# A change to a kernel

A Trainium2 kernel in raw Bass. Each change is traced through the code before it is run; then its result is given, and at the end why.

## The inputs

From the reference program:

~~~python
D_MODEL = 1024
BATCH = 1
SEQ = 1024
DEPTH = 2
DEC_BATCH = 8
DEC_SEQ = 8
PAST_LEN = 1024
PAGE_SIZE = 128
N_A_LAYERS = DEPTH // 2
N_B_LAYERS = DEPTH - N_A_LAYERS
N_HEADS = 16
HEAD_DIM = D_MODEL // N_HEADS
CONV_WIDTH = 3
D_FF = -(-8 * D_MODEL // (3 * 256)) * 256
PLE_DIM = 256
Q_BLOCK = 128
EPS = 1e-6
FORGET_BIAS_INIT = 3.0
kernel_name = "yoco_shortconv_forgetting_attn_step"
_drawn_inputs = setup_inputs
def setup_inputs(seed: int = 0) -> dict:
    key = jax.random.key(seed)
    ks = jax.random.split(key, 28)
    n_pages = PAST_LEN // PAGE_SIZE
    n_used = DEC_BATCH * n_pages
    n_pool = n_used + n_used // 4
    def nrm(k, shape, scale):
        return jax.random.normal(k, shape, jnp.float32) * scale
    return {
        'x_prompt': nrm(ks[0], (BATCH, SEQ, D_MODEL), 1.0),
        'x_sample': nrm(ks[1], (DEC_BATCH, DEC_SEQ, D_MODEL), 1.0),
        'state_conv': nrm(ks[2], (N_A_LAYERS, DEC_BATCH, CONV_WIDTH - 1, D_MODEL), 1.0),
        'cache_k': nrm(ks[3], (n_pool, PAGE_SIZE, N_HEADS, HEAD_DIM), 1.0),
        'cache_v': nrm(ks[4], (n_pool, PAGE_SIZE, N_HEADS, HEAD_DIM), 1.0),
        'cache_logf': jax.nn.log_sigmoid(FORGET_BIAS_INIT + nrm(ks[5], (n_pool, PAGE_SIZE, N_HEADS), 1.0)),
        'page_table': jax.random.permutation(ks[6], n_pool)[:n_used].reshape(DEC_BATCH, n_pages).astype(jnp.int32),
        'p_prompt': nrm(ks[7], (DEPTH, BATCH, SEQ, PLE_DIM), 1.0),
        'p_sample': nrm(ks[8], (DEPTH, DEC_BATCH, DEC_SEQ, PLE_DIM), 1.0),
        'norm_g': 1.0 + nrm(ks[9], (DEPTH, 4, D_MODEL), 0.02),
        'w_in': nrm(ks[10], (N_A_LAYERS, D_MODEL, 3 * D_MODEL), D_MODEL ** -0.5),
        'w_conv': nrm(ks[11], (N_A_LAYERS, CONV_WIDTH, D_MODEL), CONV_WIDTH ** -0.5),
        'w_out': nrm(ks[12], (N_A_LAYERS, D_MODEL, D_MODEL), D_MODEL ** -0.5),
        'g_kv': 1.0 + nrm(ks[13], (D_MODEL,), 0.02),
        'w_k': nrm(ks[14], (D_MODEL, D_MODEL), D_MODEL ** -0.5),
        'w_v': nrm(ks[15], (D_MODEL, D_MODEL), D_MODEL ** -0.5),
        'w_f': nrm(ks[16], (D_MODEL, N_HEADS), D_MODEL ** -0.5),
        'b_f': FORGET_BIAS_INIT + nrm(ks[17], (N_HEADS,), 0.1),
        'w_q': nrm(ks[18], (N_B_LAYERS, D_MODEL, D_MODEL), D_MODEL ** -0.5),
        'w_o': nrm(ks[19], (N_B_LAYERS, D_MODEL, D_MODEL), D_MODEL ** -0.5),
        'w_gate': nrm(ks[20], (DEPTH, D_MODEL, D_FF), D_MODEL ** -0.5),
        'w_up': nrm(ks[21], (DEPTH, D_MODEL, D_FF), D_MODEL ** -0.5),
        'w_down': nrm(ks[22], (DEPTH, D_FF, D_MODEL), D_FF ** -0.5),
        'w_ple': nrm(ks[23], (DEPTH, PLE_DIM, D_MODEL), PLE_DIM ** -0.5),
        'w_ple_gate': nrm(ks[24], (DEPTH, D_MODEL, D_MODEL), D_MODEL ** -0.5),
    }
def setup_inputs(seed=0):
    import zlib
    import numpy as np
    out = dict(_drawn_inputs(seed))
    spreads = {}
    factors = {'g_kv': 2.74}
    for name, (base, spread) in spreads.items():
        noise = np.random.default_rng([zlib.crc32(name.encode()), seed]).standard_normal(out[name].shape)
        drawn = base * np.exp(spread * noise) if base else spread * noise
        out[name] = __import__('jax').numpy.asarray(drawn.astype(out[name].dtype))
    for name, factor in factors.items():
        out[name] = (out[name] * factor).astype(out[name].dtype)
    return out
~~~

## The kernel

This version passes the check below. Parts that the changes do not touch are left out, as marked.

~~~python
from contextlib import ExitStack
import concourse.bass as bass
from concourse import mybir
F32 = mybir.dt.float32
F32R = mybir.dt.float32r
I32 = mybir.dt.int32
ALU = mybir.AluOpType
ACT = mybir.ActivationFunctionType
AX_X = mybir.AxisListType.X
ds = bass.ds
P = 128
D = 1024
C = D // P
SEQ = 1024
NB, NQ = 8, 8
NS = NB * NQ
T = SEQ + NS
# ... lines 18 to 25 left out
NT = len(TILES)
# ... lines 27 to 31 left out
SLAB0, BLK0 = {}, {}
_s = _b = 0
for _name, _ns, _nb in STAGES:
    SLAB0[_name], BLK0[_name] = _s, _b
# ... lines 36 to 41 left out
POST = [("post", 0), ("post", 1), ("post", 2)]
STEP0 = {"n_in": 0, "n_ffn0": 3, "n_kv": 6, "n_ffn1": 9}
XS0 = {"in": 0, "ffn0": 3, "pg0": 6, "kvq": 9, "o": 12, "ffn1": 15, "pg1": 18}
# ... lines 45 to 51 left out
A_H, A_XH, A_XL, A_Y, A_G = (B0 + i * REG for i in range(5))
# ... lines 53 to 57 left out
def trunk(nc, ins, outs):
# ... lines 59 to 68 left out
    xs_hi = sb("xs_hi", [P, C, T], F32R, A_XH)
    xs_lo = sb("xs_lo", [P, C, T], F32R, A_XL)
# ... lines 71 to 98 left out
    pT_hi = sb("pT_hi", [P, 2, T], F32R, A_G)
    pT_lo = sb("pT_lo", [P, 2, T], F32R, A_G + 8704)
    wp_hi = sb("wp_hi", [P, 2, 1024], F32R, A_G + 17408)
# ... lines 102 to 179 left out
    with ExitStack() as ctx:
        psum = ctx.enter_context(nc.psum_tensor("psum", [P, 8, 512], F32))
        def sem(name):
            return ctx.enter_context(nc.semaphore(name))
        def acc(b, t):
            return psum[:, 3 * (b % 2) + t, 0:TILES[t][1]]
# ... lines 186 to 189 left out
        acc_ready = sem("acc_ready")
# ... lines 191 to 202 left out
        h_ready = sem("h_ready")
        xs_hi_ready, xs_ready = sem("xs_hi_ready"), sem("xs_ready")
# ... lines 205 to 299 left out
        def _(sp):
# ... lines 301 to 350 left out
            sp.wait_ge(acc_ready, NT * (BLK0["v"] + 8))
# ... lines 352 to 357 left out
            for g in range(H):
# ... lines 359 to 363 left out
                if g == 2:
                    sp.wait_ge(acc_free, ACCS + NT * (BLK0["v"] + 8))
# ... lines 366 to 388 left out
        def _(pool):
# ... lines 390 to 436 left out
            def ffn(layer):
                pool.wait_ge(h_dve, 6 * layer + 6)
                pool.memset(y[:, :, :], 0.0).then_inc(y_zero, 1)
                pool.wait_ge(acc_ready, NT * (BLK0[f"pp{layer}"] - C))
# ... lines 441 to 453 left out
            pool.wait_ge(acc_free, ACCS + NT * (BLK0["k"] + 8))
# ... lines 455 to 468 left out
            pool.wait_ge(acc_ready, NT * (BLK0["v"] + 8))
            def load_head(g):
# ... lines 471 to 475 left out
                for half in range(2):
                    part = slice(DH * half, DH * half + DH)
# ... lines 478 to 556 left out
        def _(act_e):
# ... lines 558 to 573 left out
            def hi_run(n, count, gain=None):
                for j in range(n, n + count):
                    hi(j, gain)
            def block_squares(name, src, m, done, count):
                act_e.wait_ge(done, count)
# ... lines 579 to 583 left out
            def norm(name, seq, xs0, raw_split=False):
                s0, pending = STEP0[name], None
                for k, (kind, t) in enumerate(seq):
                    s = s0 + k
                    t0, n = TILES[t]
                    if kind == "post" or name == "n_kv":
                        act_e.wait_ge(post_sum, 3 * PQ[name] + t + 1)
                    else:
                        if name in HR0:
                            act_e.wait_ge(h_ready, HR0[name] + t + 1)
                        for j in range(4):
                            q = SQ0[name] + 4 * t + j
                            act_e.wait_ge(sq_used, q + 1)
                            A(sqp[q % 2][:, :, 0:n], h[:, 2 * j:2 * j + 2, t0:t0 + n], ACT.Square)\
                                .then_inc(sq_ready, 1)
                        act_e.wait_ge(sq_used, 2 + SQ0[name] + 4 * t + 4)
                    A(psum[:, 6 + s % 2, 0:n], psum[:, 6 + s % 2, 0:n], ACT.Sqrt, bias=eps_c[:, :], scale=1.0 / D)\
                        .then_inc(std_ready, 1)
                    if pending is not None:
                        pending()
                        pending = None
                    if kind == "pre":
                        def pending(s=s, t=t, t0=t0, n=n):
                            act_e.wait_ge(rb_used, s + 1)
                            A(xs_hi[:, :, t0:t0 + n], xn[t % 2][:, :, 0:n], ACT.Copy).then_inc(xs_hi_ready, 1)
                    elif raw_split:
                        def pending(t=t, t0=t0, n=n):
                            act_e.wait_ge(h_ready, HR0[name] + t + 1)
                            A(xs_hi[:, :, t0:t0 + n], h[:, :, t0:t0 + n], ACT.Copy).then_inc(xs_hi_ready, 1)
                if pending is not None:
                    pending()
            def joint(name, y_, squares, post_row, pre_row, ffn_slab):
                b, n0, b0 = JOINT[name], SLAB0[name], BLK0[name]
                def take(m, t):
                    t0, n = TILES[t]
                    act_e.wait_ge(acc_ready, ready(b0 + m, t))
# ... lines 620 to 622 left out
                    A(dst[:, t0:t0 + n], acc(b0 + m, t), ACT.Square).then_inc(tile_squared, 1)
                    A(y_[:, m, t0:t0 + n], acc(b0 + m, t), ACT.Copy, scale=vecT[:, m, post_row:post_row + 1])\
                        .then_inc(acc_free, 1)
                def high(t, half):
                    t0, n = TILES[t]
                    act_e.wait_ge(h_dve, 6 * b + 2 * t + half + 1)
                    for c in range(4 * half, 4 * half + 4):
                        ins = A(xs_hi[:, c, t0:t0 + n], h[:, c, t0:t0 + n], ACT.Copy,
# ... lines 631 to 697 left out
            norm("n_in", PRE, XS0["in"])
# ... lines 699 to 711 left out
            def ffn(layer):
                name = f"ffn{layer}"
                n0, b0 = SLAB0[name], BLK0[name]
# ... lines 715 to 733 left out
                def down(n, i=None, squares=False):
# ... lines 735 to 737 left out
                    else:
                        for m in range(C):
                            block_squares(f"n_ffn{layer}", y, m, acc_free, ACCS + NT * (b0 + 124 + m + 1))
# ... lines 741 to 748 left out
            def ple(layer):
                for tb, (t0, n) in enumerate(TOKB):
                    q = layer * NTB + tb
                    act_e.wait_ge(p_tr, q + 1)
                    A(pT_hi[:, :, t0:t0 + n], psum[:, tb % 6, 0:2 * P].rearrange("p (c t) -> p c t", c=2)[:, :, 0:n],
                      ACT.Copy).then_inc(p_hi_ready, 1)
                for u in range(2):
                    n = SLAB0[f"pp{layer}"] + u
                    act_e.wait_ge(raw_landed[n % RAWS], 16 * (n // RAWS + 1))
                    A(wp_hi[:, u, :], raw[n % RAWS][:, :], ACT.Copy).then_inc(hi_ready, 1)
                hi_run(SLAB0[f"pg{layer}"], 1)
                norm(f"n_ffn{layer}", POST, XS0[f"pg{layer}"], raw_split=True)
                n0, b0 = SLAB0[f"pg{layer}"], BLK0[f"pg{layer}"]
                def split_hi(t):
                    t0, n = TILES[t]
                    act_e.wait_ge(ple_added, NT * (C - 1) + t + 1)
                    A(xs_hi[:, :, t0:t0 + n], h[:, :, t0:t0 + n], ACT.Copy).then_inc(xs_hi_ready, 1)
                for m in range(C):
# ... lines 767 to 769 left out
                    for t, (t0, n) in enumerate(TILES):
                        q = (layer * C + m) * NT + t
                        act_e.wait_ge(acc_ready, NT * (b0 + 2 * m + 1) + t + 1)
                        if q >= NT:
                            act_e.wait_ge(ple_added, q + 1 - NT)
                        A(act[:, t0:t0 + n], acc(b0 + 2 * m + 1, t), ACT.Sigmoid).then_inc(ple_sig, 1)
# ... lines 776 to 785 left out
            norm("n_kv", POST, XS0["kvq"])
# ... lines 787 to 807 left out
            act_e.wait_ge(acc_free, ACCS + NT * (BLK0["v"] + 8))
# ... lines 809 to 848 left out
            def page_half(pg, count):
                act_e.wait_ge(st_ready, count)
# ... lines 851 to 858 left out
            def sample_probT(b, count):
                act_e.wait_ge(spv_done, b * (NPG + 1) + NPG + 1)
                act_e.wait_ge(st_ready, count + 1)
                A(sprobT[:, 0:4, :], psum[:, 4, :].rearrange("p (c t) -> p c t", c=4), ACT.Copy).then_inc(st_act, 1)
                act_e.wait_ge(st_ready, count + 3)
# ... lines 864 to 869 left out
            def next_in(b, count):
                act_e.wait_ge(st_ready, count + 1)
# ... lines 872 to 874 left out
                for pg in range(4):
                    page_half(pg, count + (3 + 2 * pg))
# ... lines 877 to 900 left out
            for t, (t0, n) in enumerate(TILES):
                A(xs_hi[:, :, t0:t0 + n], qo[:, :, t0:t0 + n], ACT.Copy).then_inc(xs_hi_ready, 1)
# ... lines 903 to 909 left out
        def _(dve):
# ... lines 911 to 913 left out
            def lo(n, gain=None, i=None, per=0):
# ... lines 915 to 919 left out
                else:
                    for c in range(C):
                        k = slice(c * P, (c + 1) * P)
# ... lines 923 to 925 left out
            def lo_run(n, count, gain=None):
                for j in range(n, n + count):
                    lo(j, gain)
            def tile_ready(blk, t, last=False, two=False, second=0):
                dve.wait_ge(acc_ready, ready(blk, t, two, second))
                if last:
                    dve.sem_inc(slab_used, 1)
            def norm(name, seq, ysrc, post_row, pre_row, xs0, raw_split=False):
                s0, pending = STEP0[name], None
                for k, (kind, t) in enumerate(seq):
                    s = s0 + k
                    t0, n = TILES[t]
                    rb = psum[:, 6 + s % 2, 0:n]
                    dve.wait_ge(std_ready, s + 1)
                    V.reciprocal(rb, rb).then_inc(rb_ready, 1)
                    if kind == "pre" and t == 2:
                        dve.wait_ge(xs_ready, xs0 + 1)
                    dve.wait_ge(rb_ready, s + 1)
                    for c in range(C):
                        if kind == "post":
                            ins = V.scalar_tensor_tensor(ysrc[:, c, t0:t0 + n], ysrc[:, c, t0:t0 + n],
                                                         vecT[:, c, post_row:post_row + 1], rb, ALU.mult, ALU.mult)
                        elif pre_row is not None:
                            ins = V.scalar_tensor_tensor(xn[t % 2][:, c, 0:n], h[:, c, t0:t0 + n],
                                                         vecT[:, c, pre_row:pre_row + 1], rb, ALU.mult, ALU.mult)
                        else:
                            ins = V.tensor_tensor(xn[t % 2][:, c, 0:n], h[:, c, t0:t0 + n], rb, ALU.mult)
                    ins.then_inc(rb_used, 1)
                    if kind == "post":
                        dve.wait_ge(rb_used, s + 1)
                        V.tensor_tensor(h[:, :, t0:t0 + n], h[:, :, t0:t0 + n], ysrc[:, :, t0:t0 + n], ALU.add)\
                            .then_inc(h_ready, 1)
                    if pending is not None:
                        pending()
                        pending = None
                    if kind == "pre" or raw_split:
                        src = xn[t % 2][:, :, 0:n] if kind == "pre" else h[:, :, t0:t0 + n]
                        def pending(t=t, t0=t0, n=n, src=src):
                            dve.wait_ge(xs_hi_ready, xs0 + t + 1)
                            V.tensor_tensor(xs_lo[:, :, t0:t0 + n], src, xs_hi[:, :, t0:t0 + n].bitcast(F32),
                                            ALU.subtract).then_inc(xs_ready, 1)
                if pending is not None:
                    pending()
# ... lines 969 to 997 left out
            norm("n_in", PRE, None, None, ROW_G + 0, XS0["in"])
            V.memset(cup[:, 0:2], 0.0).then_inc(conv_step, 1)
            with dve.Fori(0, C // 2) as i:
                for u in range(2):
# ... lines 1002 to 1013 left out
                    for part, dst in enumerate((bgate, zconv)):
                        lo(3 * u + part + 1, None, i, 6)
                        for t, (t0, n) in enumerate(TILES):
                            tile_ready(blk + part, t, t == NT - 1)
                            copy(f(dst[:, mm, t0:t0 + n]), acc(3 * u + part, t)).then_inc(acc_free, 1)
# ... lines 1019 to 1021 left out
                    for t, (t0, n) in enumerate(TILES):
                        tile_ready(blk + 2, t, t == NT - 1)
                        np_ = min(t0 + n, SEQ) - t0
                        ins = V.tensor_tensor(cup[:, 2 + t0:2 + t0 + np_], f(zconv[:, mm, t0:t0 + np_]),
                                              acc(3 * u + 2, t)[:, 0:np_], ALU.mult)
                        if np_ < n:
                            step(ins)
                            ins = V.tensor_tensor(cup_s[:, :, 2:], f(zconv[:, mm, SEQ:T]).rearrange("p (b t) -> p b t", b=NB),
                                                  acc(3 * u + 2, t)[:, np_:n].rearrange("p (b t) -> p b t", b=NB), ALU.mult)
# ... lines 1031 to 1059 left out
            def plain(name, dst, gain_next, scale=None, gain=None, squares=None, after=None, skip=0,
                      scale_of=None):
                n0, b0 = SLAB0[name], BLK0[name]
                for m in range(C):
# ... lines 1064 to 1069 left out
                    for t, (t0, n) in enumerate(TILES):
# ... lines 1071 to 1073 left out
                        if scale is None:
                            V.tensor_copy(dst[:, m, t0:t0 + n], acc(b0 + m, t)).then_inc(acc_free, 1)
                        else:
                            V.scalar_tensor_tensor(dst[:, m, t0:t0 + n], acc(b0 + m, t), scale, rbB[:, t0:t0 + n],
# ... lines 1078 to 1088 left out
            def joint(name, y_, squares, pre_row, xs0):
                b, n0, b0 = JOINT[name], SLAB0[name], BLK0[name]
# ... lines 1091 to 1097 left out
                def scaled(t, half):
                    t0, n = TILES[t]
                    k = slice(4 * half, 4 * half + 4)
# ... lines 1101 to 1104 left out
                def added(t, half):
                    t0, n = TILES[t]
                    k = slice(4 * half, 4 * half + 4)
                    dve.wait_ge(y_scaled, 6 * b + 2 * t + half + 1)
                    V.tensor_tensor(h[:, k, t0:t0 + n], h[:, k, t0:t0 + n], y_[:, k, t0:t0 + n], ALU.add).then_inc(h_dve, 1)
                def low(t):
                    t0, n = TILES[t]
                    dve.wait_ge(xs_hi_ready, xs0 + t + 1)
                    for c in range(C):
                        ins = V.scalar_tensor_tensor(xs_lo[:, c, t0:t0 + n], h[:, c, t0:t0 + n],
                                                     vecT[:, c, pre_row:pre_row + 1],
                                                     xs_hi[:, c, t0:t0 + n].bitcast(F32), ALU.mult, ALU.subtract)
# ... lines 1117 to 1146 left out
            joint("out", y_mix, psq, ROW_G + 2, XS0["ffn0"])
            def ffn(layer):
                name = f"ffn{layer}"
                n0, b0, c0 = SLAB0[name], BLK0[name], layer * 22
                def gate_up(slab, blk, chunk, par, i=None, first=False):
                    for j in range(2):
                        two = first and j == 0
                        if not first:
                            lo(slab + 2 * j + 1, None, i, 12)
                        for t, (t0, n) in enumerate(TILES):
                            if two:
                                if t == 1:
                                    tile_ready(blk, 2, True, True)
                                    lo(slab + 2)
# ... lines 1161 to 1164 left out
                            V.tensor_tensor(act[:, t0:t0 + n], acc(2 * j, t), rbB[:, t0:t0 + n], ALU.mult)\
# ... lines 1166 to 1176 left out
                        if two:
                            lo(slab + 3)
                        else:
                            lo(slab + 2 * j + 2, None, i, 12)
                        dve.wait_ge(acc_free, blk * NT + (ACCS + (2 * j + 1) * NT))
                        for t in range(NT + 1):
                            if t < NT:
# ... lines 1184 to 1186 left out
                                V.tensor_tensor(act[:, t0:t0 + n], act[:, t0:t0 + n], acc(2 * j + 1, t), ALU.mult)\
# ... lines 1188 to 1196 left out
                def down(slab, blk, i=None, squares=None):
                    for s in range(2):
                        if s == 0:
                            lo(slab + 1, None, i, 12)
                        elif not squares:
                            lo(slab + 2, None, i, 12)
                        if s == 0:
                            dve.wait_ge(acc_free, blk * NT + ACCS)
                        for m in range(4):
                            for t, (t0, n) in enumerate(TILES):
                                tile_ready(blk + 4 * s + m, t, m == 3 and t == NT - 1)
                                yy = y[:, 4 * s + m, t0:t0 + n]
                                V.tensor_tensor(yy, yy, acc(m, t), ALU.add).then_inc(acc_free, 1)
# ... lines 1210 to 1220 left out
                down(n0 + 64, b0 + 124, None, f"n_ffn{layer}")
            def ple(layer):
                for tb, (t0, n) in enumerate(TOKB):
                    dve.wait_ge(p_hi_ready, layer * NTB + tb + 1)
                    V.tensor_tensor(pT_lo[:, :, t0:t0 + n],
                                    psum[:, tb % 6, 0:2 * P].rearrange("p (c t) -> p c t", c=2)[:, :, 0:n],
                                    pT_hi[:, :, t0:t0 + n].bitcast(F32), ALU.subtract).then_inc(p_ready, 1)
                for u in range(2):
                    n = SLAB0[f"pp{layer}"] + u
                    dve.wait_ge(hi_ready, n + 1)
                    V.tensor_tensor(wp_lo[:, u, :], raw[n % RAWS][:, :], wp_hi[:, u, :].bitcast(F32), ALU.subtract)\
# ... lines 1232 to 1235 left out
                dve.wait_ge(acc_free, ACCS + NT * BLK0[f"pg{layer}"])
                norm(f"n_ffn{layer}", POST, y, ROW_G + 4 * layer + 3, None, XS0[f"pg{layer}"], raw_split=True)
                n0, b0 = SLAB0[f"pg{layer}"], BLK0[f"pg{layer}"]
                def split_lo(t):
                    t0, n = TILES[t]
                    dve.wait_ge(ple_added, NT * (C - 1) + t + 1)
                    dve.wait_ge(xs_hi_ready, XS0["kvq"] + t + 1)
                    V.tensor_tensor(xs_lo[:, :, t0:t0 + n], h[:, :, t0:t0 + n], xs_hi[:, :, t0:t0 + n].bitcast(F32),
                                    ALU.subtract).then_inc(xs_ready, 1)
                for m in range(C):
                    if n0 + m + 1 < SLABS:
                        lo_run(n0 + m + 1, 1, ROW_KV if n0 + m + 1 == SLAB0["k"] else None)
                    for t, (t0, n) in enumerate(TILES):
# ... lines 1249 to 1252 left out
                        V.tensor_tensor(act[:, t0:t0 + n], act[:, t0:t0 + n], acc(b0 + 2 * m, t), ALU.mult)\
# ... lines 1254 to 1364 left out
            def page_half(pg, count):
                dve.wait_ge(st_ready, count)
# ... lines 1367 to 1384 left out
                V.tensor_tensor(sstat[:, 5:6], sstat[:, 3:4], sstat[:, 4:5], ALU.add).then_inc(sp_step, 1)
                dve.wait_ge(sp_step, b * 4 + 3)
                V.reciprocal(sstat[:, 6:7], sstat[:, 5:6]).then_inc(sp_step, 1)
            def sample_out(b, count):
                dve.wait_ge(spv_done, b * (NPG + 1) + NPG + 1)
                dve.wait_ge(st_ready, count + 2)
                V.tensor_copy(sprobT[:, 4:8, :], psum[:, 5, :].rearrange("p (c t) -> p c t", c=4)).then_inc(st_dve, 1)
                dve.wait_ge(spv_done, b * (NPG + 1) + 2 * (NPG + 1))
                V.tensor_scalar(o_rows[:, :], psum[:, 7, 0:2 * P], sstat[:, 6:7], None, ALU.mult).then_inc(so_rows, 1)
            def out_back(b):
                dve.wait_ge(so_tr, b + 1)
                cols = ds(b * NQ + SEQ, NQ)
                for i in range(2):
                    copy(qo_pairs(DH, P, i, cols), po_pairs(DH, P, i)).then_inc(so_taken, 1)
            def next_in(b, par, count, act_count, dve_count):
                dve.wait_ge(st_ready, count + 2)
                if not (isinstance(b, int) and b == 0):
                    dve.wait_ge(cum_ready, b)
                V.tensor_copy(lf_pageT[:, 512:1024], psum[0:H, 5, :]).then_inc(st_dve, 1)
                for pg in range(4):
                    page_half(pg, count + (4 + 2 * pg))
                    if pg == 0:
                        dve.wait_ge(st_act, act_count + 2)
                        dve.wait_ge(st_dve, dve_count + 2)
                        V.tensor_tensor_scan(cum[:, :], one16[:, :].broadcast_to([H, NK]), lf_pageT[:, :], 0.0,
                                             ALU.mult, ALU.add).then_inc(cum_ready, 1)
                    elif pg == 1:
                        dve.wait_ge(cum_ready, b + 1)
                        V.tensor_scalar(cum_new[par][:, :], fsum_new[:, :], cum[:, NK - 1:NK], None, ALU.add)\
                            .then_inc(fb_ready, 1)
                    if pg == 0 and not (isinstance(b, int) and b < 2):
                        out_back(b - 2)
            def sequence(b, par, first, last):
                n0 = st_before(b)[0]
                for pg in range(4, 8):
                    page_half(pg, n0 + (2 * (pg - 4) + 2))
                    if pg == 4 and not first:
                        sample_max(b - 1, 1 - par)
                    elif pg == 6 and not first:
                        row_sums(b - 1)
                if not last:
                    queries(b + 1, 1 - par)
                if not first:
                    sample_out(b - 1, n0 + 8)
                if not last:
                    next_in(b + 1, 1 - par, *st_mid(b, first))
            dve.wait_ge(qbd_zero, 2)
            queries(0, 0)
            next_in(0, 0, 3, 2, 1)
            sequence(0, 0, True, False)
            with dve.Fori(0, NB // 2 - 1) as i:
                sequence(i * 2 + 1, 1, False, False)
                sequence(i * 2 + 2, 0, False, False)
            sequence(NB - 1, 1, False, True)
            out_back(NB - 2)
            sample_max(NB - 1, 1)
            row_sums(NB - 1)
            sample_out(NB - 1, 21 * NB)
            lo_run(SLAB0["o"], 1)
            out_back(NB - 1)
            for t, (t0, n) in enumerate(TILES):
                dve.wait_ge(xs_hi_ready, XS0["o"] + t + 1)
                if t == 0:
                    dve.wait_ge(so_taken, 4 * NB)
                V.tensor_tensor(xs_lo[:, :, t0:t0 + n], qo[:, :, t0:t0 + n], xs_hi[:, :, t0:t0 + n].bitcast(F32),
                                ALU.subtract).then_inc(xs_ready, 1)
            joint("o", y, psq_att, ROW_G + 6, XS0["ffn1"])
            ffn(1)
            ple(1)
            dve.wait_ge(ple_added, 2 * C * NT)
            for tb in range(NTB):
                row(TR_Y, tb)
        @block.tensor
        def _(pe):
            M = nc.tensor.matmul
            def three(out, wh, wl, xh, xl, first, last):
                M(out, wh, xh, start=first, stop=False)
                M(out, wh, xl, start=False, stop=False)
                return M(out, wl, xh, start=False, stop=last)
            def slab(n, i=None, per=0):
# ... lines 1465 to 1471 stand in the diff
                    for c in range(C):
# ... lines 1473 to 1478 stand in the diff
                        wh, _ = weights(sl, slice(c * P, (c + 1) * P))
                        ins = M(out, wh, xl[:, c, t0:t0 + n], start=False, stop=c == C - 1)
                    ins.then_inc(acc_ready, 1)
            def block8(blk, par, sl, xh, xl, xs0=None, after_tile=None):
                for t, (t0, n) in enumerate(TILES):
                    pe.wait_ge(acc_free, blk * NT + (t + 1))
                    if xs0 is not None:
                        tile_in_parts([(acc(par, t), sl)], xh, xl, xs0, t)
                    else:
                        for c in range(C):
                            wh, wl = weights(sl, slice(c * P, (c + 1) * P))
                            ins = three(acc(par, t), wh, wl, xh[:, c, t0:t0 + n], xl[:, c, t0:t0 + n],
                                        c == 0, c == C - 1)
                        ins.then_inc(acc_ready, 1)
                    if after_tile:
                        after_tile(par, t)
            def transposes_in(tr0, src_of):
                for tb, (t0, n) in enumerate(TOKB):
                    g = tr0 + tb
                    if g >= 3:
                        pe.wait_ge(tr_act, g - 2)
                        pe.wait_ge(tr_dve, g - 2)
                    for half in range(2):
                        for c in range(4):
                            ins = src_of(tb, t0, n, half, c, 2 * (g % 3) + half)
                        ins.then_inc(tr_ready, 1)
            def norm(name, seq, take=None):
                all_ones = ones[:, 0:1].broadcast_to([P, P])
                for k, (kind, t) in enumerate(seq):
                    if take is not None and k not in take:
                        continue
                    s = STEP0[name] + k
                    t0, n = TILES[t]
                    if s >= 2:
                        pe.wait_ge(rb_used, s - 1)
                    out = psum[:, 6 + s % 2, 0:n]
                    if kind == "post" or name == "n_kv":
                        pe.wait_ge(psq_added, 7 * PQ[name] + 7)
                        M(out, all_ones, SSUM[name][:, t0:t0 + n], start=True, stop=True).then_inc(post_sum, 1)
                        continue
                    for j in range(4):
                        q = SQ0[name] + 4 * t + j
                        pe.wait_ge(sq_ready, q + 1)
                        M(out, all_ones, sqp[q % 2][:, 0, 0:n], start=j == 0, stop=False)
                        M(out, all_ones, sqp[q % 2][:, 1, 0:n], start=False, stop=j == 3).then_inc(sq_used, 1)
            pe.sem_inc(sq_used, 2)
            pe.wait_ge(consts, 4)
            def x_in(tb, t0, n, half, c, bank):
                src = x_nat[:, tb, :] if tb < 8 else xs_nat[:, :]
                if half == 0 and c == 0:
                    pe.wait_ge(x_landed[tb], 16)
                f0 = (4 * half + c) * P
                return nc.tensor.transpose(psum[:, bank, c * P:c * P + n], src[:, f0:f0 + P], ident[0:n, 0:n])
            transposes_in(TR_X, x_in)
            pe.wait_ge(vec_landed, 64)
            for c in range(C):
                ins = nc.tensor.transpose(psum[:, 6, c * NVEC:(c + 1) * NVEC], vec_nat[:, c * P:(c + 1) * P],
                                          ident[0:NVEC, 0:NVEC])
            ins.then_inc(vec_tr, 1)
            pe.wait_ge(vec_done, 1)
            pe.wait_ge(tr_act, NTB)
            pe.wait_ge(tr_dve, NTB)
            norm("n_in", PRE)
            with pe.Fori(0, C // 2) as i:
                for u in range(6):
                    slab(u, i, 6)
                    block8(i * 6 + u, u, u, xs_hi, xs_lo, XS0["in"])
            def plain(name, xh, xl, xs0=None, after=None, start=0, stop=C, after_tile=None):
                for m in range(start, stop):
                    slab(SLAB0[name] + m)
                    block8(BLK0[name] + m, m, SLAB0[name] + m, xh, xl, xs0, after_tile)
                    if after:
                        after(m)
            slab(SLAB0["out"])
            pe.wait_ge(mix_ready, C - 1)
            for t, (t0, n) in enumerate(TILES):
                pe.wait_ge(acc_free, BLK0["out"] * NT + (t + 1))
                for c in range(C - 1):
                    wh, wl = weights(SLAB0["out"], slice(c * P, (c + 1) * P))
                    three(acc(0, t), wh, wl, mix_hi[:, c, t0:t0 + n], mix_lo[:, c, t0:t0 + n],
                          c == 0, False)
            pe.wait_ge(mix_ready, C)
            for t, (t0, n) in enumerate(TILES):
                wh, wl = weights(SLAB0["out"], slice((C - 1) * P, C * P))
                three(acc(0, t), wh, wl, mix_hi[:, C - 1, t0:t0 + n], mix_lo[:, C - 1, t0:t0 + n],
                      False, True).then_inc(acc_ready, 1)
# ... lines 1565 to 1569 left out
            def token_sums(q, src):
# ... lines 1571 to 1573 left out
                for j, off in enumerate(tok_blocks(t)):
                    c = tok_col(q, j)
                    ins = M(psum[:, 6, c:c + 1], src[:, off:off + P], ones[:, 0:1], start=True, stop=True)
# ... lines 1577 to 1583 left out
            def token_rows(q):
# ... lines 1585 to 1590 left out
                for j, off in enumerate(tok_blocks(q % NT)):
                    c = tok_col(q, j)
                    ins = M(psum[:, 7, off:off + P], tok_inv[:, c:c + 1].broadcast_to([P, P]), ident[:, :],
                            start=True, stop=True)
                ins.then_inc(row_ready, 1)
            def last_block(name, xh, xl):
                b, blk, n = JOINT[name], BLK0[name] + 7, SLAB0[name] + 7
                slab(n)
                for t, (t0, nn) in enumerate(TILES):
                    pe.wait_ge(acc_free, blk * NT + t + 1)
                    for c in range(C):
# ... lines 1602 to 1605 left out
                        wh, wl = weights(n, slice(c * P, (c + 1) * P))
                        ins = three(acc(blk, t), wh, wl, xh[:, c, t0:t0 + nn], xl[:, c, t0:t0 + nn], c == 0, c == C - 1)
                    ins.then_inc(acc_ready, 1)
            def first_pair(layer):
                name = f"ffn{layer}"
                n, blk, xs0, q = SLAB0[name], BLK0[name], XS0[name], 6 * layer
                def high(u, t, half):
                    t0, nn = TILES[t]
                    for c in range(4 * half, 4 * half + 4):
                        wh, wl = weights(n + u, slice(c * P, (c + 1) * P))
                        M(acc(blk + u, t), wh, xs_hi[:, c, t0:t0 + nn], start=c == 0, stop=False)
                        M(acc(blk + u, t), wl, xs_hi[:, c, t0:t0 + nn], start=False, stop=False)
                def low(u, t):
                    t0, nn = TILES[t]
                    for c in range(C):
                        wh, _ = weights(n + u, slice(c * P, (c + 1) * P))
                        ins = M(acc(blk + u, t), wh, xs_lo[:, c, t0:t0 + nn], start=False, stop=c == C - 1)
                    ins.then_inc(acc_ready, 1)
                slab(n)
                for t in range(NT):
                    pe.wait_ge(acc_free, blk * NT + t + 1)
                    pe.wait_ge(xs_half, NT * layer + t + 1)
                    high(0, t, 0)
                    if t == 0:
                        token_rows(q + 1)
                        post_sums(layer, 2)
                    pe.wait_ge(xs_hi_ready, xs0 + t + 1)
                    high(0, t, 1)
                    if t == 0:
                        token_rows(q + 2)
                        slab(n + 1)
                    elif t == 2:
                        token_rows(q + 3)
                        pe.wait_ge(xs_ready, xs0 + t + 1)
                        low(0, t)
                    pe.wait_ge(acc_free, (blk + 1) * NT + t + 1)
                    high(1, t, 0)
                    high(1, t, 1)
                    if t == 2:
                        pre_sums(layer, 1)
                    else:
                        pe.wait_ge(xs_ready, xs0 + t + 1)
                        low(0, t)
                    low(1, t)
                    if t == 1:
                        pre_sums(layer, 0)
                token_rows(q + 4)
            plain("out", mix_hi, mix_lo, start=1, stop=C - 1)
            pe.wait_ge(conv_rows_done, 2)
            last_block("out", mix_hi, mix_lo)
            def ffn(layer):
                name = f"ffn{layer}"
                n0, b0, c0 = SLAB0[name], BLK0[name], layer * 22
                def last_row(par, t):
                    if t == 0:
                        pre_sums(layer, 2)
                        token_rows(6 * layer + 5)
                def gate_up(n, blk, i=None, first=False):
                    if first:
                        first_pair(layer)
                    for u in range(2 if first else 0, 4):
                        slab(n + u, i, 12)
                        block8(blk + u, u, n + u, xs_hi, xs_lo, None, last_row if first and u == 2 else None)
                def down(n, blk, chunks, par, i=None):
                    pe.wait_ge(hid_ready, chunks * NT + NT)
                    for s in range(2):
                        slab(n + s, i, 12)
                        for m in range(4):
                            for t, (t0, nn) in enumerate(TILES):
                                pe.wait_ge(acc_free, blk * NT + ((4 * s + m) * NT + t + 1))
                                for c in range(2):
                                    wh, wl = weights(n + s, slice(c * 512 + m * P, c * 512 + (m + 1) * P))
                                    ins = three(acc(m, t), wh, wl, hid_hi[par][:, c, t0:t0 + nn], hid_lo[par][:, c, t0:t0 + nn],
                                                c == 0, c == 1)
                                ins.then_inc(acc_ready, 1)
                gate_up(n0, b0, None, True)
                with pe.Fori(0, 5) as i:
                    gate_up(n0 + 4, i * 24 + (b0 + 4), i)
                    down(n0 + 8, i * 24 + (b0 + 8), i * 4 + (c0 + 2), 0, i)
                    gate_up(n0 + 10, i * 24 + (b0 + 16), i)
                    down(n0 + 14, i * 24 + (b0 + 20), i * 4 + (c0 + 4), 1, i)
                down(n0 + 64, b0 + 124, c0 + 22, 0)
            def ple(layer):
                pe.wait_ge(p_landed, 16 * NTB * (layer + 1))
                pe.wait_ge(acc_free, ACCS + NT * BLK0[f"pg{layer}"])
                for tb, (t0, n) in enumerate(TOKB):
                    if tb >= 6:
                        pe.wait_ge(p_ready, layer * NTB + tb - 5)
                    for c in range(2):
# ... lines 1695 to 1703 stand in the diff
                        pe.wait_ge(acc_free, NT * b0 + (ACCS if m == 0 else 6 * m + 2 * t + 2))
                        for c in range(2):
                            k = slice(c * 512 + (m % 4) * P, c * 512 + (m % 4 + 1) * P)
                            ins = three(acc(0, t), wp_hi[:, m // 4, k], wp_lo[:, m // 4, k],
                                        pT_hi[:, c, t0:t0 + n], pT_lo[:, c, t0:t0 + n], c == 0, c == 1)
                        ins.then_inc(acc_ready, 1)
# ... lines 1710 to 1716 stand in the diff
                            ins = three(acc(1, t), wh, wl, xs_hi[:, c, t0:t0 + n], xs_lo[:, c, t0:t0 + n], c == 0, c == C - 1)
                        ins.then_inc(acc_ready, 1)
            ffn(0)
            ple(0)
            def kv_squares(m, t):
                if m == 0 and t == 2:
                    norm("n_kv", POST, (0, 1))
                elif m == 1 and t == 1:
                    norm("n_kv", POST, (2,))
            plain("k", xs_hi, xs_lo, XS0["kvq"], after_tile=kv_squares)
            pe.wait_ge(wf_lo_s, 1)
            pe.wait_ge(rb_used, STEP0["n_kv"] + NT)
            for t, (t0, n) in enumerate(TILES):
                if t == 2:
                    pe.wait_ge(f_z, 1)
                for c in range(C):
                    ins = three(psum[0:H, 6 + t % 2, 0:n], wf_hi[:, c, :], wf_lo[:, c, :],
                                xs_hi[:, c, t0:t0 + n], xs_lo[:, c, t0:t0 + n], c == 0, c == C - 1)
                ins.then_inc(f_acc, 1)
            def out_of(src):
                def go(tb, t0, n, half, c, bank):
                    return nc.tensor.transpose(psum[0:n, bank, c * P:(c + 1) * P], src[:, 4 * half + c, t0:t0 + n],
                                               ident[:, :])
                return go
            def key_row(tb):
                g, (t0, n) = TR_K + tb, TOKB[tb]
                if tb == 0:
                    pe.wait_ge(f_step, 1)
                    for b in range(NTB):
                        b0 = min(b * P, T - P)
                        ins = nc.tensor.transpose(psum[:, 6, b * H:(b + 1) * H], flog[:, b0:b0 + P], ident[0:H, 0:H])
                    ins.then_inc(f_tr, 1)
                    pe.wait_ge(f_step, 2)
                pe.wait_ge(tr_act, g)
                pe.wait_ge(tr_dve, g)
                for half in range(2):
                    for c in range(4):
                        ins = out_of(y)(tb, t0, n, half, c, 6 + half)
                    ins.then_inc(tr_ready, 1)
            pe.wait_ge(acc_free, ACCS + NT * (BLK0["k"] + 8))
            plain("q", xs_hi, xs_lo, after=key_row)
            key_row(8)
            def forget_rows(m):
                if m == 3:
                    pe.wait_ge(f_step, 6)
                    nc.tensor.transpose(psum[0:H, 6, 0:P], lf[:, 8, :], ident[:, :]).then_inc(f_tr, 1)
                if m:
                    return
                pe.wait_ge(tr_act, TR_V)
                pe.wait_ge(tr_dve, TR_V)
                for tb in range(8):
                    ins = nc.tensor.transpose(psum[0:H, 6 + tb // 4, (tb % 4) * P:(tb % 4 + 1) * P], lf[:, tb, :],
                                              ident[:, :])
                    if tb % 4 == 3:
                        ins.then_inc(f_tr, 1)
            plain("v", xs_hi, xs_lo, after=forget_rows)
            pe.wait_ge(acc_free, ACCS + NT * (BLK0["v"] + 8))
            transposes_in(TR_V, out_of(vT))
            pe.wait_ge(tr_act, TR_Y)
            pe.wait_ge(tr_dve, TR_Y)
            pe.wait_ge(mask_ready, 2)
            pe.wait_ge(f_step, 8)
            def scores(i):
                g, qb = i // NI, QBS[i % NI]
                hh, b = g % 2, S_AT[i % NI]
                if i % NI == 0:
                    pe.wait_ge(aug_landed[hh], 32 * (g // 2 + 1))
                    pe.wait_ge(low_split, 2 * g + 2)
                if i >= S_BACK[i % NI]:
                    pe.wait_ge(exp_done, i - S_BACK[i % NI] + 1)
                qs = slice(qb * P, (qb + 1) * P)
                for part in range((qb + 4) // 4):
                    k0 = 512 * part
                    k1 = min(k0 + 512, (qb + 1) * P)
                    diag = k1 == (qb + 1) * P
                    out = psum[:, b + part, 0:k1 - k0]
                    M(out, q_hl[hh][:, qs], k_hh[hh][:, k0:k1], start=True, stop=False)
                    M(out, q_high[hh][:, qs], k_low[hh][:, k0:k1], start=False, stop=not diag)
                    if diag:
                        M(psum[:, b + part, k1 - k0 - P:k1 - k0], ident_r[:, :], causal_r[:, :], start=False,
# ... lines 1797 to 1808 left out
            def outputs(p):
# ... lines 1810 to 1816 left out
                for c in range(qb[0] + 1):
                    for u in range(2):
                        if c <= qb[u]:
                            ins = M(o_view(u, qb[u]), v_keys[:, c, DH * head:DH * head + DH], probT[(2 * p + u) % 4][:, c, :],
                                    start=c == 0, stop=c == qb[u])
                ins.then_inc(pv_done, 1)
            def spread(g):
                pe.wait_ge(rinv_s, g + 1)
                pe.wait_ge(pt_act, HEADG // 2 * (g + 1) + (1 if g < H - 1 else 0))
                for k in range(0, NI, 2):
                    for u in range(2):
                        qb = QBS[k + u]
                        ins = M(psum[DH * u:DH * u + DH, 5, P * (qb // 2):P * (qb // 2) + P],
# ... lines 1830 to 1867 left out
            def rows4(j):
                return slice(QW * j, QW * j + QW)
            def pair_scores(par, out, keys, first, last):
                for i in range(2):
                    for j in range(4):
                        ins = M(out(j), qdiag[par][:, 2 * j + i, :], keys(2 * j + i), start=first and i == 0,
                                stop=last and i == 1)
                return ins
            def forget_terms(out, of, first, last):
                for j in range(4):
                    ins = M(out(j), nexpand[:, rows4(j)], of, start=first, stop=last)
# ... lines 1879 to 1890 left out
            def sample_pv(b, na, nv):
                pe.wait_ge(st_act, na + 3)
                pe.wait_ge(st_dve, nv + 2)
                for pg in range(NPG):
                    pe.wait_ge(vpage_landed[pg], b * 16 + 16)
                    for j in range(4):
                        ins = M(psum[rows4(j), 7, 0:2 * P], sprobT[:, pg, rows4(j)],
                                v_page[:, pg, 2 * P * j:2 * P * (j + 1)], start=pg == 0, stop=False)
                    ins.then_inc(spv_done, 1)
                for j in range(4):
                    ins = M(psum[rows4(j), 7, 0:2 * P], sprobT[0:NS, 8, rows4(j)],
# ... lines 1902 to 1909 left out
            def sequence(b, par, first, last):
                _, na, nv = st_before(b)
# ... lines 1912 to 1928 left out
                _, ma, mv = st_mid(b, first)
# ... lines 1930 to 1947 left out
                M(psum[:, 6, 0:NS], qsel[:, :], wmask[:, ds(b * (-NQ) + 56, NS)], start=False, stop=True)\
# ... lines 1949 to 1957 left out
            _, na, nv = st_mid(NB - 1, False)
# ... lines 1959 to 1961 left out
            plain("o", xs_hi, xs_lo, XS0["o"], stop=C - 1)
            last_block("o", xs_hi, xs_lo)
# ... lines 1964 to 1989 left out
~~~

## The check

Each version is built for the chip and then run in the instruction-level simulator with its race detector on. The run must end, and the outputs must be finite and agree with the reference within bounds. A version can fail by a data race, a semaphore race, a deadlock, NaN or inf, wrong values, a read of memory that it has not written, or a refusal by the build. The simulator fills memory that was never written with NaN and refuses most reads of bytes that still belong to an earlier tile. The race detector takes semaphore waits and drains, with what follows from them, as order. Queue order serves between TensorE's matmuls and transposes, except in the row-tile case below; on another engine it does not order a compute instruction's write after an earlier compute instruction's read, whatever the distance. It also counts as data races, when nothing orders them, two engines on one PSUM bank and 32-partition quadrant, reads included; two matmuls from different row tiles of one tiling mode into one bank and quadrant; and two Pool instructions in which different Q7 cores both read or both write the same 16 partitions, the cores being counted from each operand's start partition. A wait on an engine's compute instruction covers its earlier compute instructions. Most reads of SBUF or PSUM bytes last written under another tensor's name are refused, padding included.

## Change 1, to the kernel above

~~~diff
--- before.py
+++ after.py
@@ -1465,7 +1465,10 @@
                 pe.wait_ge(lo_ready, n + 1 if i is None else i * per + (n + 1))
             def weights(n, k):
                 return w_hi[n % HLS][:, k], w_lo[n % RAWS][:, k]
-            def tile_in_parts(blocks, xh, xl, xs0, t):
+            def keep_busy(count):
+                for j in range(count):
+                    M(psum[:, 5, 0:384], wp_hi[:, j % 2, 0:P], pT_hi[:, j % 2, 0:384], start=True, stop=True)
+            def tile_in_parts(blocks, xh, xl, xs0, t, idle=0):
                 t0, n = TILES[t]
                 pe.wait_ge(xs_hi_ready, xs0 + t + 1)
                 for out, sl in blocks:
@@ -1473,6 +1476,7 @@
                         wh, wl = weights(sl, slice(c * P, (c + 1) * P))
                         M(out, wh, xh[:, c, t0:t0 + n], start=c == 0, stop=False)
                         M(out, wl, xh[:, c, t0:t0 + n], start=False, stop=False)
+                keep_busy(idle)
                 pe.wait_ge(xs_ready, xs0 + t + 1)
                 for out, sl in blocks:
                     for c in range(C):
@@ -1695,9 +1699,11 @@
                         ins = nc.tensor.transpose(psum[:, tb % 6, c * P:c * P + n], p_nat[0:n, tb, c * P:(c + 1) * P],
                                                   ident[0:n, 0:n])
                     ins.then_inc(p_tr, 1)
-                norm(f"n_ffn{layer}", POST)
+                norm(f"n_ffn{layer}", POST, (0, 1))
                 pe.wait_ge(p_ready, (layer + 1) * NTB)
                 slab(SLAB0[f"pp{layer}"] + 1)
+                keep_busy(50)
+                norm(f"n_ffn{layer}", POST, (2,))
                 n0, b0 = SLAB0[f"pg{layer}"], BLK0[f"pg{layer}"]
                 for m in range(C):
                     for t, (t0, n) in enumerate(TILES):
@@ -1710,7 +1716,7 @@
                     slab(n0 + m)
                     for t, (t0, n) in enumerate(TILES):
                         if m == 0:
-                            tile_in_parts([(acc(1, t), n0)], xs_hi, xs_lo, XS0[f"pg{layer}"], t)
+                            tile_in_parts([(acc(1, t), n0)], xs_hi, xs_lo, XS0[f"pg{layer}"], t, (42, 32, 0)[t])
                             continue
                         for c in range(C):
                             wh, wl = weights(n0 + m, slice(c * P, (c + 1) * P))
~~~

### Trace

1. Hunks in order.
   - `keep_busy(count)` is new. It writes `psum[:, 5, 0:384]` and reads `wp_hi[:, j % 2, 0:P]` and `pT_hi[:, j % 2, 0:384]`, with no increment.
   - `tile_in_parts` gains `idle=0` and calls `keep_busy(idle)` between the high and low passes.
   - `ple` splits the PE norm into steps `(0, 1)` and `(2,)`. The `p_ready` wait, `slab(pp+1)` and `keep_busy(50)` now stand between them.
   - At m = 0, idle is 42, 32, 0 for t = 0, 1, 2.

2. Legality. `wp_hi` and `pT_hi` are F32R in SBUF with 128 partitions. The stationary operand has 128 columns and the moving one 384. The output is 384 * 4 = 1536 bytes, inside one 2 KiB bank. The `three` matmuls use the same pair of tensors, and T = 1088 holds columns 0:384.

3. Which accumulator is bank 5? `acc(b, t)` gives bank 3 * (b % 2) + t, so bank 5 is `acc(1, 2)`, and also transpose `tb % 6 == 5`. Could `keep_busy(50)` meet a reader of the ffn accumulators? PE has passed `acc_free >= ACCS + NT * BLK0[pg]` before the transposes, the same count that DVE awaits once the down blocks are taken.

4. Could it meet a reader of transpose tb = 5? ACT copies the bank to `pT_hi` and increments `p_hi_ready`. DVE waits for that, subtracts from the bank, and increments `p_ready`. PE waits for `(layer + 1) * NTB` first: all nine for layer 0, eighteen for layer 1. Both readers are finished.

5. Are the operands written? Every token slice of `pT_hi` precedes its `p_ready` increment. `wp_hi[:, 0]` and `wp_hi[:, 1]` are written by ACT with `hi_ready`; DVE waits on each before making `wp_lo`. The increment of that subtract is left out. PE reaches `wp_lo` after `slab(pp+1)`, whose `lo_ready >= n + 1` is the printed gate, and `keep_busy(50)` stands behind it. DVE issues the slabs in order, so that gate covers both halves.

6. First trip, m = 0, t = 0: the high matmuls open bank 3, then 42 matmuls write bank 5. Does a start flag there spoil the open sum? The Trainium skill's PSUM page states that `first_mm` clears bits only in the bank that holds the output, so bank 3 keeps its bits. The low pass continues with `start=False` into bank 3.

7. t = 1: bank 4 is open and 32 matmuls hit bank 5, with the same result. t = 2: idle is 0 and the first real matmul into bank 5 has `start=c == 0`, so the junk is overwritten. A non-zero idle here would destroy the sum, but the tuple gives zero. TensorE matmuls complete in program order, and all are full 128-row tiles, so row tiles do not enter.

8. Could ACT read bank 5 while the filler runs? Sigmoid waits for `NT * (b0 + 2 * m + 1) + t + 1`; for t = 2 that is the increment at the end of the third tile. Filler increments nothing, so no count moves. The pp block of m = 0 uses banks 0 to 2. For m >= 1 the filler is absent.

9. Other callers: `block8` passes no idle, so `range(0)` emits nothing, inside `Fori` included. The conv phase therefore does not read the `A_G` tensors under these names.

10. Norm split: does step 2 keep its number? `s = STEP0 + k` with k = 2, through the `take` filter. It waits `rb_used >= s - 1`, meaning step 0's reader of the same bank is done. `post_sum` still rises in tile order 0, 1, 2.

11. Deadlock? PE now awaits `p_ready` and `lo_ready` before the third sum. DVE issues all `pT_lo` and `wp_lo` work before its norm, and ACT issues all `pT_hi` and `wp_hi` work before its norm. Four DVE lines after the `wp_lo` loop are left out, but they follow those increments. Step 2 needs only step 0 to be consumed, which needs `post_sum` 1. The m loop follows step 2, so `xs_hi_ready` and `xs_ready` for all tiles can come.

12. Overwrite hazards: the filler reads `wp_hi` and `pT_hi` at m = 0, and genuine matmuls read both up to m = 7. Any later writer ordered behind those is ordered behind the filler. The filler's values are finite and never consumed.

13. Weighing: the riskiest new access is the bank 5 write, closed before the loop by the `p_ready` wait and inside it by `start=c == 0` at t = 2. The operand reads rest on `lo_ready`. No fault is met on the printed lines, and a clean run is forecast.

Verdict before the run: it passes the check (chance of passing: 93 in 100).

### Result

The version passed the check. It also gave the right result on a Trainium2 chip.

## Why change 1 passed

A near version failed with a data race:

~~~text
RaceCondition: Single-core race (core 0)
WRITE(xs_hi_50) without proper synchronization with prior op READ(xs_hi_50) which is PE instruction #7273, but this WRITE is only synchronized with PE instructions through #7224.
Prior Instruction I-12821 :  PE Matmult out=[dt.float32@psum_set+2560:[[4096, 128], [1, 384]]] in=[dt.float32r@xs_hi_50_set:[[8704, 128], [1, 384]], dt.float32r@w_hi0_59_set:[[1024, 128], [1, 128]]] start_tensor_calc=True stop_tensor_calc=True tile_size=(128, 128) tile_position=(0, 0) 
[cut]
~~~

From that version to this one:

~~~diff
--- before.py
+++ after.py
@@ -1466,8 +1466,7 @@
             def weights(n, k):
                 return w_hi[n % HLS][:, k], w_lo[n % RAWS][:, k]
-            def keep_busy(count, sl):
+            def keep_busy(count):
                 for j in range(count):
-                    wh, _ = weights(sl, slice((j % C) * P, (j % C + 1) * P))
-                    M(psum[:, 5, 0:384], wh, xs_hi[:, j % C, 0:384], start=True, stop=True)
+                    M(psum[:, 5, 0:384], wp_hi[:, j % 2, 0:P], pT_hi[:, j % 2, 0:384], start=True, stop=True)
             def tile_in_parts(blocks, xh, xl, xs0, t, idle=0):
                 t0, n = TILES[t]
@@ -1478,5 +1477,5 @@
                         M(out, wh, xh[:, c, t0:t0 + n], start=c == 0, stop=False)
                         M(out, wl, xh[:, c, t0:t0 + n], start=False, stop=False)
-                keep_busy(idle, blocks[0][1])
+                keep_busy(idle)
                 pe.wait_ge(xs_ready, xs0 + t + 1)
                 for out, sl in blocks:
@@ -1702,10 +1701,8 @@
                     ins.then_inc(p_tr, 1)
                 norm(f"n_ffn{layer}", POST, (0, 1))
-                slab(SLAB0[f"pg{layer}"])
-                pe.wait_ge(acc_ready, NT * BLK0[f"pg{layer}"])
                 pe.wait_ge(p_ready, (layer + 1) * NTB)
-                keep_busy(50, SLAB0[f"pg{layer}"])
+                slab(SLAB0[f"pp{layer}"] + 1)
+                keep_busy(50)
                 norm(f"n_ffn{layer}", POST, (2,))
-                slab(SLAB0[f"pp{layer}"] + 1)
                 n0, b0 = SLAB0[f"pg{layer}"], BLK0[f"pg{layer}"]
                 for m in range(C):
~~~

The easiest break is a filler that reads a buffer another engine still rewrites. `keep_busy(50)` runs between the sums of tile 1 and tile 2. With the second sum given, ACT can pass its next `post_sum` wait and then run the pending `A(xs_hi[:, :, t0:t0 + n], h[:, :, t0:t0 + n], ACT.Copy)` for tile 0, gated by `h_ready` but by nothing after the fillers.

The near version's filler read `xs_hi[:, j % C, 0:384]`. Its message names that read: output at element 2560, which is bank 5, 384 columns, with `w_hi0` as weights. The write was synchronized with PE only through #7224, the read is #7273. The distance of 49 likely makes it one of the 50 fillers; the message does not name the write's line.

This version reads `wp_hi` and `pT_hi`. ACT has finished both for the layer before its norm, and PE stands behind `pe.wait_ge(p_ready, (layer + 1) * NTB)` and `slab(SLAB0[f"pp{layer}"] + 1)`. Real matmuls read the same tensors after the fillers. Bank 5 is free by the `p_ready` and `acc_free` waits, and at t = 2 idle is 0 and `start=c == 0` overwrites it. The deciding rule, that an engine's write after another engine's earlier read needs semaphore waits or drains, with what follows from them, that cover that read, comes from the message and the check's text.

The trace in hindsight. The forecast was right. Steps 3 to 5 decided it: bank 5 and both operands are settled before the first filler. Steps 6 and 7 rightly keep the open sums in banks 3 and 4 apart from bank 5, and step 10's split keeps step 2's number. Step 11 has one slip, which does not touch the verdict: the printed `wp_lo` subtract ends in a backslash, so the first of the four left-out lines finishes that statement and does not come after the loop. Step 5 rests on the left-out increment of the `wp_lo` subtract. Step 12 rests on unprinted later writers of the region at `A_G`; it is conditional there, and the simulator pass settles it for the checker. Step 11 skips four left-out DVE lines, and the run's end settles that doubt. The separate chip result says the values came out right there.

To carry over. When filler matmuls are put between a norm's sums, check that no engine can rewrite their operands once the earlier sums are signalled, and that their PSUM bank has no pending reader and no open accumulation.
